# A change to a kernel

A Trainium2 kernel in Tile for eight cores. Each change is traced through the code before it is run; then its result is given, and at the end why.

## The inputs

From the reference program:

~~~python
D_MODEL = 2048
BATCH = 1
SEQ = 512
DEPTH = 1
HEAD_DIM = 64
N_Q_HEADS = 16
N_KV_HEADS = 2
Q_PER_KV = N_Q_HEADS // N_KV_HEADS
ATTN_WIDTH = N_Q_HEADS * HEAD_DIM
KV_WIDTH = N_KV_HEADS * HEAD_DIM
WINDOW = 128
BLOCK = 128
ROPE_THETA = 10000.0
CONV_WIDTH = D_MODEL - ATTN_WIDTH
CONV_GROUPS = CONV_WIDTH // HEAD_DIM
SHORT_CONV_K = 3
MIX_WIDTH = ATTN_WIDTH + CONV_WIDTH
IN_WIDTH = ATTN_WIDTH + 2 * KV_WIDTH + 3 * CONV_WIDTH
D_FF = 5632
FFN_CONV_K = 3
LN_EPS = 1e-5
DEEPNORM_ALPHA = (2 * DEPTH) ** 0.25
DEEPNORM_BETA = (8 * DEPTH) ** -0.25
NEG_INF = -1e30
kernel_name = "hymba_swa_sink_shortconv_convffn_deepnorm"
_drawn_inputs = setup_float32
def setup_float32(seed: int = 0) -> dict:
    key = jax.random.key(0)
    ks = jax.random.split(key, 12)
    f32 = jnp.float32
    x = jax.random.normal(ks[0], (BATCH, SEQ, D_MODEL), f32)
    w_in = jax.random.normal(ks[1], (DEPTH, D_MODEL, IN_WIDTH), f32) * D_MODEL ** -0.5
    attn_sinks = jax.random.normal(ks[2], (DEPTH, N_Q_HEADS), f32) * 0.5
    short_conv_w = jax.random.normal(ks[3], (DEPTH, SHORT_CONV_K, CONV_WIDTH), f32) * SHORT_CONV_K ** -0.5
    w_out = jax.random.normal(ks[4], (DEPTH, MIX_WIDTH, D_MODEL), f32) * (MIX_WIDTH ** -0.5 * DEEPNORM_BETA)
    ln1_g = 1.0 + 0.02 * jax.random.normal(ks[5], (DEPTH, D_MODEL), f32)
    ln1_b = 0.02 * jax.random.normal(ks[6], (DEPTH, D_MODEL), f32)
    ffn_w_up = jax.random.normal(ks[7], (DEPTH, D_MODEL, 2 * D_FF), f32) * D_MODEL ** -0.5
    ffn_conv_w = jax.random.normal(ks[8], (DEPTH, FFN_CONV_K, 2 * D_FF), f32) * FFN_CONV_K ** -0.5
    ffn_w_down = jax.random.normal(ks[9], (DEPTH, D_FF, D_MODEL), f32) * (D_FF ** -0.5 * DEEPNORM_BETA)
    ln2_g = 1.0 + 0.02 * jax.random.normal(ks[10], (DEPTH, D_MODEL), f32)
    ln2_b = 0.02 * jax.random.normal(ks[11], (DEPTH, D_MODEL), f32)
    return {"x": x, "w_in": w_in, "attn_sinks": attn_sinks, "short_conv_w": short_conv_w,
            "w_out": w_out, "ln1_g": ln1_g, "ln1_b": ln1_b, "ffn_w_up": ffn_w_up,
            "ffn_conv_w": ffn_conv_w, "ffn_w_down": ffn_w_down, "ln2_g": ln2_g, "ln2_b": ln2_b}
def setup_float32(seed=0):
    import zlib
    import numpy as np
    out = dict(_drawn_inputs(seed))
    spreads = {}
    factors = {'attn_sinks': 22.813, 'ln2_g': 8.208, 'ln2_b': 8.33}
    for name, (base, spread) in spreads.items():
        noise = np.random.default_rng([zlib.crc32(name.encode()), seed]).standard_normal(out[name].shape)
        drawn = base * np.exp(spread * noise) if base else spread * noise
        out[name] = __import__('jax').numpy.asarray(drawn.astype(out[name].dtype))
    for name, factor in factors.items():
        out[name] = (out[name] * factor).astype(out[name].dtype)
    return out
def setup_inputs():
    return {k: jnp.asarray(v).astype(jnp.bfloat16) for k, v in setup_float32(0).items()}
~~~

## The kernel

This version passes the check below.

~~~python
import numpy as np
import ml_dtypes
from concourse import bass, mybir
BF = mybir.dt.bfloat16
F32 = mybir.dt.float32
OP = mybir.AluOpType
AF = mybir.ActivationFunctionType
ALL = ("core_a", "core_b", "hbm")
ALPHA = 2.0 ** 0.25
EPS = 1e-5
NEG = -1e30
H = 256
def input_shard_spec():
    return {
        "w_out": (None, None, ALL),
        "ffn_w_down": (None, None, ALL),
        "short_conv_w": (None, None, ALL),
        "attn_sinks": (None, ALL),
    }
def _constants():
    mats = np.zeros((128, 4, 128), np.float32)
    mats[:, 0, :] = np.eye(128)
    for b in (0, 64):
        for i in range(32):
            mats[b + 32 + i, 1, b + i] = -1.0
            mats[b + i, 1, b + 32 + i] = 1.0
    for i in range(64):
        mats[i, 2, i] = 1.0
        mats[i, 2, 64 + i] = 1.0
    for b in (0, 64):
        for i in range(32):
            mats[32 + i, 3, b + i] = -1.0
            mats[i, 3, b + 32 + i] = 1.0
    inv = 10000.0 ** (-np.arange(32, dtype=np.float64) / 32)
    ang = np.arange(512, dtype=np.float64)[None, :] * inv[:, None]
    trig = np.stack([np.tile(np.cos(ang), (4, 1)), np.tile(np.sin(ang), (4, 1))], 1)
    return mats.astype(ml_dtypes.bfloat16), trig.astype(np.float32).astype(ml_dtypes.bfloat16)
def kernel(tc, ins, outs):
    nc = tc.nc
    PE, V, A, G, SP = nc.tensor, nc.vector, nc.scalar, nc.gpsimd, nc.sync
    x, w_in, w_up, w_dn = ins["x"], ins["w_in"], ins["ffn_w_up"], ins["ffn_w_down"]
    cw = ins["ffn_conv_w"]
    out = outs[0]
    mats_np, trig_np = _constants()
    mats_d = nc.inline_tensor(mats_np, name="c_mats")
    trig_d = nc.inline_tensor(trig_np, name="c_trig")
    from contextlib import ExitStack
    with ExitStack() as es:
        pp = es.enter_context(tc.sbuf_pool(name="pp", bufs=1))
        wp = es.enter_context(tc.sbuf_pool(name="wp", bufs=1))
        tp = es.enter_context(tc.sbuf_pool(name="tp", bufs=2))
        ps = es.enter_context(tc.psum_pool(name="ps", bufs=8))
        KB = 1024
        def bank(shape, dt, name):
            return ps.tile(shape, dt, tag="b", name=name)
        xin = wp.tile([128, 4, 2048], BF, name="xin", offset=0)
        xT = wp.tile([128, 16, 512], BF, name="xT", offset=16 * KB)
        wi = [wp.tile([128, 16, 128], BF, name=f"wi{i}", offset=(32 + 4 * i) * KB) for i in range(5)]
        HW = H + 2
        hR = [[wp.tile([128, 8, HW], BF, name=f"hR{h}{j}", offset=52 * KB + (2 * h + j) * 4160) for j in range(2)] for h in range(2)]
        mR = [pp.tile([128, 8 * 130], F32, name=f"mR{i}") for i in range(4)]
        mRv = [[mR[h * 2 + p][:].bitcast(BF)[:, 0 : 8 * H].rearrange("p (r f) -> p r f", r=8) for p in range(2)] for h in range(2)]
        oRf = [t[:].rearrange("p (r f) -> p r f", r=8) for t in mR]
        oRv = [t[:].bitcast(BF).rearrange("p (r f) -> p r f", r=8) for t in mR]
        aR = [[pp.tile([128, 8, H], BF, name=f"aR{h}{j}") for j in range(5)] for h in range(2)]
        aHt = pp.tile([128, 8, H], BF, name="aHt")
        aH = [aHt[64 * h : 64 * h + 64, :, :] for h in range(2)]
        aHc = [pp.tile([128, 4, H], BF, name=f"aHc{h}") for h in range(2)]
        sR = [pp.tile([128, 8, 4], F32, name=f"sR{h}") for h in range(2)]
        recv = [m for m in mR] + [t for r in hR for t in r] + [t for r in aR for t in r] + [aHt] + sR
        mats = pp.tile([128, 3, 128], BF, name="mats")
        identt = pp.tile([128, 128], BF, name="identt")
        trig = pp.tile([128, 2, 512], BF, name="trig")
        mask = pp.tile([128, 2, 256], BF, name="mask")
        wo = pp.tile([128, 16, 256], BF, name="wo")
        wuA = [pp.tile([128, 16, 256], BF, name=f"wuA{s}") for s in range(2)]
        KB0 = 9
        wuB0 = pp.tile([128, KB0, 960], BF, name="wuB0")
        xoT = pp.tile([128, 2, 512], BF, name="xoT")
        xoG = pp.tile([128, 2, 512], BF, name="xoG")
        vrows = pp.tile([64, 128], BF, name="vrows")
        vw = pp.tile([6, 2, 3, 128], BF, name="vw")
        vec = pp.tile([128, 72], F32, name="vec")
        gown = pp.tile([128, 4], F32, name="gown")
        sink = pp.tile([128, 2], F32, name="sink")
        sinkb = pp.tile([128, 2], BF, name="sinkb")
        kr = pp.tile([128, 640], BF, name="kr")
        vtok = pp.tile([128, 4, 64], BF, name="vtok")
        chs = pp.tile([128, 514], BF, name="chs")
        ones = pp.tile([128, 128], BF, name="ones")
        mhalf = pp.tile([128, 2], F32, name="mhalf")
        epst = pp.tile([128, 1], F32, name="epst")
        stc = pp.tile([128, 11, 2], F32, name="stc")
        pidv = V.partition_id()
        pida = A.partition_id()
        kvR = aHt
        kvs = pp.tile([128, 256], BF, name="kvs")
        pidp = PE.partition_id()
        ident = identt[:]
        es.enter_context(tc.manual_schedule(engines={mybir.EngineType.PE, mybir.EngineType.Pool, mybir.EngineType.SP, mybir.EngineType.DVE, mybir.EngineType.Activation}))
        def after(d, e):
            tc.add_manual_dep(d.ins, e.ins.name, mybir.DependencyInfo(mybir.DependencyClass.Sync, mybir.DependencyReason.DATA), reason="pace")
        paced = []
        def pace(o, i):
            d = SP.dma_start(out=o, in_=i)
            if len(paced) >= 2:
                after(d, paced[-2])
            paced.append(d)
            return d
        V.memset(ones[:], 1.0)
        V.memset(vrows[32:64, :], 0.0)
        V.memset(vw[:], 0.0)
        G.memset(identt[:], 1.0)
        G.affine_select(out=identt[:], in_=identt[:], pattern=[[1, 128]], compare_op=OP.is_equal, fill=0.0, base=0, channel_multiplier=-1)
        def load_x(h, f0, f1):
            SP.dma_start(out=xin[:, 2 * h : 2 * h + 2, f0:f1], in_=x[0, h * H : (h + 1) * H, f0:f1].rearrange("(b p) f -> p b f", p=128))
        def load_wi(i, cols, k0, k1, fn):
            o = 0
            for c0, n in cols:
                fn(wi[i][:, k0:k1, o : o + n], w_in[0, k0 * 128 : k1 * 128, bass.ds(c0, n)].rearrange("(k p) f -> p k f", p=128))
                o += n
        def plain(o, i):
            SP.dma_start(out=o, in_=i)
        load_x(0, 0, 512)
        load_x(0, 512, 1024)
        pid = SP.partition_id()
        def cw_rows(t):
            SP.dma_start(out=vw[0:5, :, t, :], in_=cw3[t, :, bass.ds(pid * 704, 640)].rearrange("s (c f) -> c s f", c=5))
        cw3 = cw[0, :, :].rearrange("t (s f) -> t s f", s=2)
        for c in range(4):
            if c > 1:
                load_x(0, c * 512, c * 512 + 512)
            load_wi(1, [(pid * 128, 128)], 4 * c, 4 * c + 4, plain)
        SP.dma_start(out=sinkb[:], in_=ins["attn_sinks"][0, :].partition_broadcast(128))
        load_wi(2, [(pid * 128 + 2304, 128)], 0, 8, plain)
        SP.dma_start(out=vrows[32:35, :], in_=ins["short_conv_w"][0, :, :])
        load_wi(2, [(pid * 128 + 2304, 128)], 8, 16, plain)
        cw_rows(0)
        load_x(1, 0, 1024)
        SP.dma_start(out=vrows[0:16, :], in_=ins["ln1_g"][0, :].rearrange("(k f) -> k f", f=128))
        load_x(1, 1024, 2048)
        SP.dma_start(out=vrows[16:32, :], in_=ins["ln1_b"][0, :].rearrange("(k f) -> k f", f=128))
        SP.dma_start(out=mats[:], in_=mats_d[:, 1:4, :])
        load_wi(0, [((pid // 4) * 64 + 1024, 64)], 0, 16, plain)
        cw_rows(1)
        SP.dma_start(out=wi[0][:, :, 64:128], in_=w_in[0, :, bass.ds((pid // 4) * 64 + 1152, 64)].rearrange("(k p) f -> p k f", p=128))
        cw_rows(2)
        SP.dma_start(out=trig[:], in_=trig_d[:, :, :])
        SP.dma_start(out=vw[5:6, 0, :, :].rearrange("p t (s f) -> p (t s) f", s=2), in_=cw3[:, :, bass.ds(pid * 704 + 640, 64)].rearrange("t s f -> (t s) f"))
        for i, c0 in ((3, 3328), (4, 1280)):
            load_wi(i, [(pid * 128 + c0, 128)], 0, 8, pace)
            load_wi(i, [(pid * 128 + c0, 128)], 8, 16, pace)
        for q in range(2):
            pace(wo[:, q * 8 : q * 8 + 8, :], ins["w_out"][0, q * 1024 : q * 1024 + 1024, :].rearrange("(k p) f -> p k f", p=128))
        for q in range(2):
            for s in range(2):
                pace(wuA[s][:, q * 8 : q * 8 + 8, :], w_up[0, q * 1024 : q * 1024 + 1024, bass.ds(pid * 704 + 5632 * s, 256)].rearrange("(k p) f -> p k f", p=128))
        def load_wuB(t, k0, ka, kb):
            for s in range(2):
                pace(t[:, ka - k0 : kb - k0, s * 512 : s * 512 + 448], w_up[0, ka * 128 : kb * 128, bass.ds(pid * 704 + 5632 * s + 256, 448)].rearrange("(k p) f -> p k f", p=128))
        V.memset(kvs[:, 192:256], 0.0)
        V.memset(epst[:], EPS)
        V.memset(mhalf[:], -0.5)
        V.memset(kr[:, 0:128], 0.0)
        V.memset(chs[:, 0:2], 0.0)
        G.memset(mask[:], 0.0)
        G.memset(mask[:, 0, 0:128], NEG)
        G.affine_select(out=mask[:], in_=mask[:], pattern=[[0, 2], [1, 256]], compare_op=OP.is_gt, fill=NEG, base=0, channel_multiplier=-1)
        G.affine_select(out=mask[:], in_=mask[:], pattern=[[0, 2], [-1, 256]], compare_op=OP.is_ge, fill=NEG, base=128, channel_multiplier=1)
        dmy = pp.tile([128, 2], F32, name="dmy")
        A.activation(dmy[:], mhalf[:], AF.Exp)
        nsem = 1 + 4 + 6 + 12 + 4
        cc = es.enter_context(tc.collective(replica_groups=[list(range(8))], shared_outs=[t[:] for t in recv], sems=nsem))
        sem_i = [0]
        def gather(dst, src, acq):
            s = cc.sems[sem_i[0]]
            sem_i[0] += 1
            inc = cc.remote_dma_broadcast_einops(dst, src, remote_sem=s, repeat="R p f -> S p R f")
            cc.wait_inc(s, 16, acquire=[acq])
        def copy_to(eng, o, i):
            if eng is A:
                A.activation(o, i, AF.Copy)
            else:
                V.tensor_copy(o, i)
        def trc(h, c):
            t = bank([128, 4, H], BF, f"xt{h}{c}")
            for kk in range(4):
                for b in range(2):
                    PE.transpose(t[:, kk, b * 128 : b * 128 + 128], xin[:, 2 * h + b, (4 * c + kk) * 128 : (4 * c + kk + 1) * 128], ident)
            copy_to((V, A)[c % 2], xT[:, 4 * c : 4 * c + 4, h * H : (h + 1) * H], t[:])
        def proj_part(t, i, h, k0, k1):
            for k in range(k0, k1):
                PE.matmul(t[:], wi[i][:, k, :], xT[:, k, h * H : (h + 1) * H], start=(k == 0), stop=(k == 15))
        def proj(i, h):
            t = bank([128, H], F32, f"pj{i}{h}")
            for k in range(16):
                PE.matmul(t[:], wi[i][:, k, :], xT[:, k, h * H : (h + 1) * H], start=(k == 0), stop=(k == 15))
            return t
        def cosv(h):
            return trig[:, 0, h * H : (h + 1) * H]
        def sinv(h):
            return trig[:, 1, h * H : (h + 1) * H]
        def kv_send():
            t = bank([128, 128], F32, "kvp")
            q4 = pidp % 4
            for k in range(16):
                PE.matmul(t[:], wi[0][:, k, :], xT[:, k, bass.ds(q4 * 128, 128)], start=(k == 0), stop=(k == 15))
            kvb = tp.tile([128, 128], BF, tag="kvb", bufs=1)
            A.activation(kvb[:], t[:], AF.Copy)
            return kvb
        def kv_send2(kvb):
            kd = bank([128, 2, 128], F32, "kd")
            PE.matmul(kd[:, 0, :], mats[:, 1, :], kvb[:], start=True, stop=True)
            PE.matmul(kd[:, 1, :], mats[:, 2, :], kvb[:], start=True, stop=True)
            vt = bank([128, 128], BF, "vt")
            PE.transpose(vt[:], kvb[:], ident)
            A.activation(kvs[:, 128:192], vt[:, 64:128], AF.Copy)
            v4 = pidv % 4
            t1 = tp.tile([128, 128], BF, tag="k1", bufs=1)
            t2 = tp.tile([128, 128], BF, tag="k2", bufs=1)
            V.tensor_tensor(t1[:], kd[:, 0, :], trig[:, 0, bass.ds(v4 * 128, 128)], op=OP.mult)
            V.tensor_tensor(t2[:], kd[:, 1, :], trig[:, 1, bass.ds(v4 * 128, 128)], op=OP.mult)
            V.tensor_tensor(kvs[:, 0:128], t1[:], t2[:], op=OP.add)
            gather(kvR[:], kvs[:], kvR[:])
        def kv_recv():
            V.tensor_copy(kr[:, 128:640].rearrange("p (a b) -> p a b", a=4), kvR[:, bass.ds((pidv // 4) * 4, 4), 0:128])
            A.activation(vtok[:], kvR[:, bass.ds((pida // 4) * 4, 4), 128:192], AF.Copy)
        def q_cast(h, t):
            qb = tp.tile([128, H], BF, tag="qb")
            A.activation(qb[:], t[:], AF.Copy, scale=0.125)
            return qb
        def q_post(h, qb):
            qd = bank([128, H], F32, f"qd{h}")
            PE.matmul(qd[:], mats[:, 0, :], qb[:], start=True, stop=True)
            t1 = tp.tile([128, H], BF, tag="t1")
            t2 = tp.tile([128, H], BF, tag="t2")
            qr = tp.tile([128, H], BF, tag="qr")
            V.tensor_tensor(t1[:], qb[:], cosv(h), op=OP.mult)
            V.tensor_tensor(t2[:], qd[:], sinv(h), op=OP.mult)
            V.tensor_tensor(qr[:], t1[:], t2[:], op=OP.add)
            return qr
        def scores(h, qr):
            ss = wp.tile([128, 2, 2, 256], F32, name=f"ss{h}", offset=4 * KB * h)
            mx = tp.tile([128, 4], F32, tag="mx")
            for hd in range(2):
                sp = bank([128, 2, 256], F32, f"sp{h}{hd}")
                for b in range(2):
                    PE.matmul(sp[:, b, :], qr[hd * 64 : hd * 64 + 64, b * 128 : (b + 1) * 128],
                              kr[hd * 64 : hd * 64 + 64, (2 * h + b) * 128 : (2 * h + b) * 128 + 256], start=True, stop=True)
                for b in range(2):
                    V.tensor_tensor_reduce(out=ss[:, hd, b, :], in0=sp[:, b, :], in1=mask[:, h + b if h == 0 else 1, :],
                                           scale=1.0, scalar=sink[:, hd : hd + 1], op0=OP.add, op1=OP.max,
                                           accum_out=mx[:, hd * 2 + b : hd * 2 + b + 1])
            return ss, mx
        def softmax(h, ss, mx):
            ng = tp.tile([128, 4], F32, tag="ng")
            ek = tp.tile([128, 4], F32, tag="ek")
            sm = tp.tile([128, 4], F32, tag="sm")
            pu = wp.tile([128, 4, 256], BF, name=f"pu{h}", offset=(8 + 2 * h) * KB)
            V.tensor_scalar(ng[:], mx[:], -1.0, None, op0=OP.mult)
            for hd in range(2):
                for b in range(2):
                    u = hd * 2 + b
                    A.activation(pu[:, u, :], ss[:, hd, b, :], AF.Exp, bias=ng[:, u : u + 1], accum_out=sm[:, u : u + 1])
                A.activation(ek[:, 2 * hd : 2 * hd + 2], ng[:, 2 * hd : 2 * hd + 2], AF.Exp, bias=sink[:, hd : hd + 1])
            return pu, sm, ek
        def probs(pu, sm, ek):
            dn = tp.tile([128, 4], F32, tag="dn")
            V.tensor_tensor(dn[:], sm[:], ek[:], op=OP.add)
            rc = tp.tile([128, 4], F32, tag="rc")
            V.reciprocal(rc[:], dn[:])
            for u in range(4):
                V.tensor_scalar(pu[:, u, :], pu[:, u, :], rc[:, u : u + 1], None, op0=OP.mult)
            return pu
        def ptr(h, pn):
            pT = wp.tile([128, 8, 128], BF, name=f"pT{h}", offset=(12 + 2 * h) * KB)
            t = bank([128, 8, 128], BF, f"pt{h}")
            for u in range(4):
                for kb in range(2):
                    PE.transpose(t[:, u * 2 + kb, :], pn[:, u, kb * 128 : (kb + 1) * 128], ident)
            V.tensor_copy(pT[:, 0:4, :], t[:, 0:4, :])
            A.activation(pT[:, 4:8, :], t[:, 4:8, :], AF.Copy)
            return pT
        def pv(h, pT):
            o = bank([128, H], F32, f"pv{h}")
            for hd in range(2):
                for b in range(2):
                    kbs = [kb for kb in range(2) if 2 * h + b - 1 + kb >= 0]
                    for kb in kbs:
                        PE.matmul(o[hd * 64 : hd * 64 + 64, b * 128 : (b + 1) * 128], vtok[:, 2 * h + b - 1 + kb, :],
                                  pT[:, (hd * 2 + b) * 2 + kb, :], start=(kb == kbs[0]), stop=(kb == kbs[-1]))
            ma = tp.tile([128, H], BF, tag="ma")
            A.activation(ma[:], o[:], AF.Copy)
            gather(mRv[h][0], ma[:], mR[2 * h][:])
        def conv_c(h, t):
            cb = tp.tile([128, H], BF, tag="cb")
            A.activation(cb[:], t[:], AF.Copy)
            return cb
        def conv_h(h, t, cb):
            b0 = h * H
            V.tensor_tensor(chs[:, 2 + b0 : 2 + b0 + H], t[:], cb[:], op=OP.mult)
            y1 = tp.tile([128, H], BF, tag="y1", bufs=3)
            A.activation(y1[:], chs[:, 2 + b0 : 2 + b0 + H], AF.Copy, scale=vec[:, 70:71])
            return y1
        def conv_h2(h, y1):
            b0 = h * H
            y2 = tp.tile([128, H], BF, tag="y2", bufs=2)
            y3 = tp.tile([128, H], BF, tag="y2", bufs=2)
            V.scalar_tensor_tensor(y2[:], chs[:, 1 + b0 : 1 + b0 + H], vec[:, 69:70], y1[:], op0=OP.mult, op1=OP.add)
            V.scalar_tensor_tensor(y3[:], chs[:, b0 : b0 + H], vec[:, 68:69], y2[:], op0=OP.mult, op1=OP.add)
            return y3
        def conv_b(h, t, y3):
            mc = tp.tile([128, H], BF, tag="mc", bufs=2)
            V.tensor_tensor(mc[:], t[:], y3[:], op=OP.mult)
            gather(mRv[h][1], mc[:], mR[2 * h + 1][:])
        wm = bank([128, 128], F32, "warm")
        for i in range(22):
            PE.matmul(wm[:], ones[:], ones[:], start=True, stop=True)
        tq0 = bank([128, H], F32, "q0")
        trc(0, 0)
        trc(0, 1)
        proj_part(tq0, 1, 0, 0, 4)
        trc(0, 2)
        proj_part(tq0, 1, 0, 4, 8)
        trc(0, 3)
        proj_part(tq0, 1, 0, 8, 12)
        proj_part(tq0, 1, 0, 12, 16)
        qbA = q_cast(0, tq0)
        t = proj(2, 0)
        cbA = conv_c(0, t)
        for c in range(4):
            trc(1, c)
        kvb = kv_send()
        t = proj(1, 1)
        V.tensor_copy(sink[:], sinkb[:])
        kv_send2(kvb)
        qbB = q_cast(1, t)
        qrA = q_post(0, qbA)
        t = proj(2, 1)
        qrB = q_post(1, qbB)
        cbB = conv_c(1, t)
        A.activation(xoT[:], xT[:, bass.ds(pida * 2, 2), :], AF.Copy, scale=ALPHA)
        vp = bank([128, 128], BF, "vp")
        for i in range(6):
            PE.transpose(vp[:, i * 6 : i * 6 + 6], vw[:, i % 2, i // 2, :], identt[0:6, 0:6])
        PE.transpose(vp[:, 64:128], vrows[:], identt[0:64, 0:64])
        V.tensor_copy(vec[:, 0:36], vp[:, 0:36])
        V.tensor_copy(vec[:, 36:71], vp[:, 64:99])
        th = proj(3, 0)
        kv_recv()
        scA = scores(0, qrA)
        smA = softmax(0, *scA)
        scB = scores(1, qrB)
        y1A = conv_h(0, th, cbA)
        smB = softmax(1, *scB)
        th = proj(3, 1)
        pnA = probs(*smA)
        y3A = conv_h2(0, y1A)
        t = proj(4, 0)
        conv_b(0, t, y3A)
        pTA = ptr(0, pnA)
        y1B = conv_h(1, th, cbB)
        t = bank([128, H], F32, "pj41")
        proj_part(t, 4, 1, 0, 8)
        pv(0, pTA)
        pnB = probs(*smB)
        y3B = conv_h2(1, y1B)
        proj_part(t, 4, 1, 8, 16)
        conv_b(1, t, y3B)
        pTB = ptr(1, pnB)
        V.tensor_copy(gown[:, 0:2], vec[:, bass.ds(pidv * 2 + 36, 2)])
        V.tensor_copy(gown[:, 2:4], vec[:, bass.ds(pidv * 2 + 52, 2)])
        for j in range(2):
            V.tensor_scalar(xoG[:, j, :], xoT[:, j, :], gown[:, j : j + 1], None, op0=OP.mult)
        for j in range(2):
            V.tensor_scalar(hR[0][j][:, :, H : H + 1], vec[:, 36 + j : 52 : 2].rearrange("p (r o) -> p r o", o=1), -1.0, None, op0=OP.mult)
            V.tensor_copy(hR[0][j][:, :, H + 1 : H + 2], vec[:, 52 + j : 68 : 2].rearrange("p (r o) -> p r o", o=1))
        wd = wp.tile([128, 44, 256], BF, name="wd", offset=16 * KB)
        us = [wp.tile([128, 516], BF, name=f"us{c}", offset=16 * KB + 44 * 512 + c * 1056) for c in range(11)]
        x1o = wp.tile([128, 2, 512], BF, name="x1o", offset=50 * KB)
        for c in range(11):
            V.memset(us[c][:, 0:2], 0.0)
        last_mm = [None]
        def op_mm(t, h, j, p):
            for i in range(8):
                last_mm[0] = PE.matmul(t[:], wo[:, p * 8 + i, j * 128 : (j + 1) * 128], mRv[h][p][:, i, :], start=(p == 1 and i == 0), stop=(p == 0 and i == 7))
        def oproj(h, j, t):
            op_mm(t, h, j, 0)
            hg = tp.tile([128, H], BF, tag="hg")
            V.scalar_tensor_tensor(hg[:], t[:], gown[:, j : j + 1], xoG[:, j, h * H : (h + 1) * H], op0=OP.mult, op1=OP.add)
            gather(hR[h][j][:, :, 0:H], hg[:], hR[h][j][:])
            hb = tp.tile([128, H], BF, tag=f"hb{j}")
            V.tensor_tensor(hb[:], xoT[:, j, h * H : (h + 1) * H], t[:], op=OP.add)
            sq = tp.tile([128, H], BF, tag=f"sq{j}", bufs=1)
            A.activation(sq[:], hb[:], AF.Square)
            return hb, sq
        def stats(h, hs):
            t = bank([128, 4], F32, f"st{h}")
            for tb in range(2):
                for s in range(2):
                    for j in range(2):
                        PE.matmul(t[:, tb * 2 + s : tb * 2 + s + 1], hs[j][s][:, tb * 128 : (tb + 1) * 128], ones[:, 0:1], start=(j == 0), stop=(j == 1))
            sf = tp.tile([128, 4], F32, tag="sf")
            A.activation(sf[:], t[:], AF.Copy)
            gather(sR[h][:], sf[:], sR[h][:])
        def rstd_of(tot, n, tag):
            me = tp.tile([128, n, 2], F32, tag=tag + "me")
            V.tensor_scalar(me[:], tot, 1.0 / 2048, None, op0=OP.mult)
            m2 = tp.tile([128, n], F32, tag=tag + "m2")
            V.tensor_tensor(m2[:], me[:, :, 0], me[:, :, 0], op=OP.mult)
            va = tp.tile([128, n], F32, tag=tag + "va")
            V.scalar_tensor_tensor(va[:], me[:, :, 1], EPS, m2[:], op0=OP.add, op1=OP.subtract)
            rs = tp.tile([128, n], F32, tag=tag + "rs")
            G.tensor_tensor(rs[:], va[:], mhalf[:, 0:n], op=OP.pow)
            mr = tp.tile([128, n], F32, tag=tag + "mr")
            V.tensor_tensor(mr[:], me[:, :, 0], rs[:], op=OP.mult)
            return rs, mr
        def ln1_scale(h):
            tot = tp.tile([128, 2, 2], F32, tag="tot")
            V.tensor_reduce(tot[:].rearrange("p a b -> p (a b)"), sR[h][:].rearrange("p r c -> p c r"), axis=mybir.AxisListType.X, op=OP.add)
            rs, mr = rstd_of(tot[:], 2, "l1")
            dg = tp.tile([128, 4, 128], BF, tag="dg", bufs=1)
            for i, v in enumerate((rs, mr)):
                for tb in range(2):
                    V.tensor_scalar(dg[:, i * 2 + tb, :], ident, v[:, tb : tb + 1], None, op0=OP.mult)
            return dg
        def ln1_bc(h, dg):
            t = bank([128, 2, H], F32, f"bc{h}")
            for i in range(2):
                for tb in range(2):
                    PE.matmul(t[:, i, tb * 128 : (tb + 1) * 128], ones[:], dg[:, i * 2 + tb, :], start=True, stop=True)
            bc = tp.tile([128, 2, H], BF, tag="bc")
            V.tensor_copy(bc[:, 0, :], t[:, 0, :])
            A.activation(bc[:, 1, :], t[:, 1, :], AF.Copy)
            return bc
        def own_x1(h, bc, hs):
            for j in range(2):
                w = x1o[:, j, h * H : (h + 1) * H]
                V.tensor_tensor(w, hs[j][0][:], bc[:, 0, :], op=OP.mult)
                V.tensor_tensor(w, w, bc[:, 1, :], op=OP.subtract)
                V.tensor_scalar(w, w, gown[:, j : j + 1], gown[:, 2 + j : 3 + j], op0=OP.mult, op1=OP.add)
        KO = [r * 2 + j for j in range(2) for r in range(8)]
        def wslice(c, k):
            s, j = divmod(c, 5)
            if c < 10 and j < 2:
                return wuA[s][:, k, j * 128 : j * 128 + 128]
            t, kk = (wuB0, k) if k < KB0 else (wuB1, k - KB0)
            o = 384 if c == 10 else s * 512 + (j - 2) * 128
            return t[:, kk, o : o + 128]
        def up_mm(c, h):
            n = HW if h == 0 else H
            t = bank([128, HW], F32, f"up{h}{c}")
            for i, k in enumerate(KO):
                PE.matmul(t[:, 0:n], wslice(c, k), hR[h][k % 2][:, k // 2, 0:n], start=(i == 0), stop=(i == 15))
            return t
        def cvec(c, tap):
            i = tap * 12 + (5 if c == 10 else c if c < 5 else c + 1)
            return vec[:, i : i + 1]
        pend = []
        va_of = {}
        def flush_a():
            if pend:
                c, h, v0 = pend[0]
                b0 = h * H
                v1 = tp.tile([128, H], BF, tag="y2", bufs=2)
                V.scalar_tensor_tensor(v1[:], us[c][:, 1 + b0 : 1 + b0 + H], cvec(c, 1), v0[:], op0=OP.mult, op1=OP.add)
                pend[0] = (c, h, v1)
        def flush_b():
            if not pend:
                return
            c, h, v1 = pend.pop()
            b0 = h * H
            v2 = tp.tile([128, H], BF, tag="y1", bufs=3)
            V.scalar_tensor_tensor(v2[:], us[c][:, b0 : b0 + H], cvec(c, 0), v1[:], op0=OP.mult, op1=OP.add)
            sa = tp.tile([128, H], BF, tag="qb")
            if c < 5:
                A.activation(sa[:], v2[:], AF.Silu)
                va_of[h] = sa
            elif c < 10:
                at = tp.tile([128, H], BF, tag="ma")
                V.tensor_tensor(at[:], va_of[h][:], v2[:], op=OP.mult)
                gather(aR[h][c - 5][:], at[:], aR[h][c - 5][:])
            else:
                A.activation(sa[64:128, :], v2[0:64, :], AF.Silu)
                att = tp.tile([128, H], BF, tag="mc", bufs=2)
                at = att[64 * h : 64 * h + 64, :]
                V.tensor_tensor(at, sa[64:128, :], v2[64:128, :], op=OP.mult)
                gather(aH[h], at, aH[h])
        def conv_u(c, h, t, bc):
            b0 = h * H
            if h == 0:
                V.tensor_copy(stc[:, c, :], t[:, H : H + 2])
            z = tp.tile([128, H], BF, tag="t1")
            m = tp.tile([128, H], BF, tag="t2")
            v0 = tp.tile([128, H], BF, tag="qr")
            u = us[c][:, 2 + b0 : 2 + b0 + H]
            A.activation(m[:], bc[:, 1, :], AF.Identity, scale=stc[:, c, 0:1], bias=stc[:, c, 1:2])
            V.tensor_tensor(z[:], t[:, 0:H], bc[:, 0, :], op=OP.mult)
            flush_a()
            V.tensor_tensor(u, z[:], m[:], op=OP.add)
            A.activation(v0[:], u, AF.Copy, scale=cvec(c, 2))
            flush_b()
            pend.append((c, h, v0))
        def half_copy(h):
            av = aH[h].rearrange("p (i e) f -> p e i f", e=2)
            V.tensor_copy(aHc[h][0:64, :, :], av[:, 0, :, :])
            V.tensor_copy(aHc[h][64:128, :, :], av[:, 1, :, :])
        tA = [bank([128, H], F32, f"opA{j}") for j in range(2)]
        op_mm(tA[0], 0, 0, 1)
        pv(1, pTB)
        A.activation(dmy[:], mhalf[:], AF.Silu)
        op_mm(tA[1], 0, 1, 1)
        hsA = [oproj(0, j, tA[j]) for j in range(2)]
        tB = [bank([128, H], F32, f"opB{j}") for j in range(2)]
        op_mm(tB[0], 1, 0, 1)
        op_mm(tB[1], 1, 1, 1)
        stats(0, hsA)
        hsB = [oproj(1, j, tB[j]) for j in range(2)]
        wuB1 = wp.tile([128, 16 - KB0, 960], BF, name="wuB1", offset=0)
        after(tc_first := SP.dma_start(out=wuB0[:, 0:5, 0:448], in_=w_up[0, 0:640, bass.ds(pid * 704 + 256, 448)].rearrange("(k p) f -> p k f", p=128)), last_mm[0])
        paced.append(tc_first)
        pace(wuB0[:, 0:5, 512:960], w_up[0, 0:640, bass.ds(pid * 704 + 5632 + 256, 448)].rearrange("(k p) f -> p k f", p=128))
        load_wuB(wuB0, 0, 5, 9)
        load_wuB(wuB1, KB0, KB0, 13)
        load_wuB(wuB1, KB0, 13, 16)
        for r in range(8):
            pace(wd[:, r * 5 : r * 5 + 5, :], w_dn[0, r * 704 : r * 704 + 640, :].rearrange("(j p) f -> p j f", p=128))
        wdv = w_dn[0, :, :].rearrange("(i e q) f -> e q i f", i=4, e=2)
        for e in range(2):
            pace(wd[e * 64 : e * 64 + 64, 40:44, :], wdv[e, 640:704, :, :])
        ta = up_mm(0, 0)
        dgA = ln1_scale(0)
        stats(1, hsB)
        tg = up_mm(5, 0)
        bcA = ln1_bc(0, dgA)
        conv_u(0, 0, ta, bcA)
        ta = up_mm(1, 0)
        conv_u(5, 0, tg, bcA)
        dgB = ln1_scale(1)
        tg = up_mm(6, 0)
        bcB = ln1_bc(1, dgB)
        conv_u(1, 0, ta, bcA)
        conv_u(6, 0, tg, bcA)
        for c in (0, 5, 1, 6):
            t = up_mm(c, 1)
            conv_u(c, 1, t, bcB)
        for j in range(2, 5):
            for c in (j, 5 + j):
                t = up_mm(c, 0)
                conv_u(c, 0, t, bcA)
            if j == 2:
                for w in (wuB0, wuB1):
                    V.tensor_copy(w[:, :, 448:512], w[:, :, 896:960])
        for h in range(2):
            t = up_mm(10, h)
            conv_u(10, h, t, (bcA, bcB)[h])
        own_x1(0, bcA, hsA)
        for j in range(2, 5):
            for c in (j, 5 + j):
                t = up_mm(c, 1)
                conv_u(c, 1, t, bcB)
            if j == 2:
                own_x1(1, bcB, hsB)
                half_copy(0)
            if j == 3:
                half_copy(1)
        flush_a()
        flush_b()
        A.activation(dmy[:], epst[:].to_broadcast([128, 2]), AF.Sqrt)
        x1t = wp.tile([128, 4, 256], BF, name="x1t", offset=13 * KB + 512)
        xp = bank([128, 4, 256], BF, "x1ps")
        for tb in range(4):
            for j in range(2):
                PE.transpose(xp[:, tb, j * 128 : (j + 1) * 128], x1o[:, j, tb * 128 : (tb + 1) * 128], ident)
        A.activation(x1t[:], xp[:], AF.Copy)
        gb = wp.tile([128, 2, 2048], BF, name="gb", offset=52 * KB)
        SP.dma_start(out=gb[:, 0, :], in_=ins["ln2_g"][0, :].partition_broadcast(128))
        SP.dma_start(out=gb[:, 1, :], in_=ins["ln2_b"][0, :].partition_broadcast(128))
        def down(tb):
            h, o0 = tb // 2, (tb % 2) * 128
            t = bank([128, 256], F32, f"dn{tb}")
            n = 0
            for j in range(5):
                for r in range(8):
                    PE.matmul(t[:], aR[h][j][:, r, o0 : o0 + 128], wd[:, r * 5 + j, :], start=(n == 0), stop=False)
                    n += 1
            for i in range(4):
                PE.matmul(t[:], aHc[h][:, i, o0 : o0 + 128], wd[:, 40 + i, :], start=False, stop=(i == 3))
            of = tp.tile([128, 130], F32, tag="ho")
            o = of[:].bitcast(BF)
            V.scalar_tensor_tensor(o[:, 0:256], x1t[:, tb, :], ALPHA, t[:], op0=OP.mult, op1=OP.add, accum_out=of[:, 128:129])
            sq = tp.tile([128, 256], BF, tag="cb")
            A.activation(sq[:], o[:, 0:256], AF.Square, accum_out=of[:, 129:130])
            gather(oRf[tb], of[:], mR[tb][:])
        def ln2_stats(tb):
            tot = tp.tile([128, 2], F32, tag="tot2")
            V.tensor_reduce(tot[:], oRf[tb][:, :, 128:130].rearrange("p r c -> p c r"), axis=mybir.AxisListType.X, op=OP.add)
            m2 = tp.tile([128, 1], F32, tag="l2m2")
            V.tensor_scalar(m2[:], tot[:, 0:1], tot[:, 0:1], 1.0 / 2048, op0=OP.mult, op1=OP.mult)
            va = tp.tile([128, 1], F32, tag="l2va")
            V.tensor_scalar(va[:], tot[:, 1:2], m2[:, 0:1], 0.0, op0=OP.subtract, op1=OP.max)
            sd = tp.tile([128, 1], F32, tag="l2sd")
            A.activation(sd[:], va[:], AF.Sqrt, bias=epst[:, 0:1], scale=1.0 / 2048)
            me = tp.tile([128, 1], F32, tag="l2me")
            V.tensor_scalar(me[:], tot[:, 0:1], 1.0 / 2048, None, op0=OP.mult)
            rs = tp.tile([128, 1], F32, tag="l2rs")
            V.reciprocal(rs[:], sd[:])
            nb = tp.tile([128, 1], F32, tag="l2nb")
            V.scalar_tensor_tensor(nb[:], me[:], -1.0, rs[:], op0=OP.mult, op1=OP.mult)
            return me, rs, nb
        stg = {}
        def ln2_z(eng, tb, r0, r1, me, rs, nb):
            if tb not in stg:
                stg[tb] = wp.tile([128, 8, 256], BF, name=f"so{tb}", offset=(60 + 4 * (tb % 2)) * KB + 256)
            y = stg[tb][:, r0:r1, :]
            if eng is V:
                V.tensor_scalar(y, oRv[tb][:, r0:r1, 0:256], me[:, 0:1], rs[:, 0:1], op0=OP.subtract, op1=OP.mult)
            else:
                A.activation(y, oRv[tb][:, r0:r1, 0:256], AF.Identity, scale=rs[:, 0:1], bias=nb[:, 0:1])
        def ln2_gb(eng, tb, r0, r1):
            y = stg[tb][:, r0:r1, :]
            n = r1 - r0
            gg, bb = [gb[:, i, r0 * 256 : r1 * 256].rearrange("p (r f) -> p r f", r=n) for i in range(2)]
            eng.tensor_tensor(y, y, gg, op=OP.mult)
            eng.tensor_tensor(y, y, bb, op=OP.add)
        def ln2_store(tb, r0, r1):
            SP.dma_start(out=out[0, tb * 128 : (tb + 1) * 128, r0 * 256 : r1 * 256], in_=stg[tb][:, r0:r1, :].rearrange("p r f -> p (r f)"))
        def ln2_piece(eng, tb, r0, r1, m):
            ln2_z(eng, tb, r0, r1, *m)
            ln2_gb(V, tb, r0, r1)
            ln2_store(tb, r0, r1)
        down(0)
        down(1)
        m = ln2_stats(0)
        ln2_piece(A, 0, 0, 4, m)
        ln2_piece(A, 0, 4, 8, m)
        m = ln2_stats(1)
        down(2)
        ln2_piece(A, 1, 0, 4, m)
        ln2_piece(A, 1, 4, 8, m)
        m = ln2_stats(2)
        ln2_piece(V, 2, 0, 2, m)
        down(3)
        ln2_piece(A, 2, 2, 5, m)
        ln2_piece(A, 2, 5, 8, m)
        m = ln2_stats(3)
        ln2_z(A, 3, 7, 8, *m)
        ln2_gb(G, 3, 7, 8)
        ln2_piece(V, 3, 0, 2, m)
        ln2_piece(A, 3, 2, 4, m)
        ln2_piece(A, 3, 4, 7, m)
        ln2_store(3, 7, 8)
~~~

## The check

Each version is built for the chip and then run in the instruction-level simulator with its race detector on. The run must end, and the outputs must be finite and agree with the reference within bounds. A version can fail by a data race, a semaphore race, a deadlock, NaN or inf, wrong values, a read of memory that it has not written, or a refusal by the build. The simulator fills memory that was never written with NaN and refuses most reads of bytes that still belong to an earlier tile. Tile gives a tile its slot at its first write; tiles of one tag take their slots in the order in which the code first writes them, while other ready work may be reordered; a deadlock over slots is found when the kernel is built. The race detector takes semaphore waits and drains, with what follows from them, as order. Queue order serves between TensorE's matmuls and transposes, except in the row-tile case below; on another engine it does not order a compute instruction's write after an earlier compute instruction's read, whatever the distance. It also counts as data races, when nothing orders them, two engines on one PSUM bank and 32-partition quadrant, reads included; two matmuls from different row tiles of one tiling mode into one bank and quadrant; and two Pool instructions in which different Q7 cores both read or both write the same 16 partitions, the cores being counted from each operand's start partition. A wait on an engine's compute instruction covers its earlier compute instructions. Most reads of SBUF or PSUM bytes last written under another tensor's name are refused, padding included.

## Change 1, to the kernel above

~~~diff
--- before.py
+++ after.py
@@ -91,13 +91,13 @@
         mhalf = pp.tile([128, 2], F32, name="mhalf")
         epst = pp.tile([128, 1], F32, name="epst")
         stc = pp.tile([128, 11, 2], F32, name="stc")
+        kvR = aHt
+        kvs = pp.tile([128, 256], BF, name="kvs")
+        ident = identt[:]
+        es.enter_context(tc.manual_schedule(engines={mybir.EngineType.PE, mybir.EngineType.Pool, mybir.EngineType.SP, mybir.EngineType.DVE, mybir.EngineType.Activation}))
+        pidp = PE.partition_id()
         pidv = V.partition_id()
         pida = A.partition_id()
-        kvR = aHt
-        kvs = pp.tile([128, 256], BF, name="kvs")
-        pidp = PE.partition_id()
-        ident = identt[:]
-        es.enter_context(tc.manual_schedule(engines={mybir.EngineType.PE, mybir.EngineType.Pool, mybir.EngineType.SP, mybir.EngineType.DVE, mybir.EngineType.Activation}))
         def after(d, e):
             tc.add_manual_dep(d.ins, e.ins.name, mybir.DependencyInfo(mybir.DependencyClass.Sync, mybir.DependencyReason.DATA), reason="pace")
         paced = []
@@ -123,12 +123,13 @@
             SP.dma_start(out=o, in_=i)
         load_x(0, 0, 512)
         load_x(0, 512, 1024)
+        load_x(0, 1024, 1536)
         pid = SP.partition_id()
         def cw_rows(t):
             SP.dma_start(out=vw[0:5, :, t, :], in_=cw3[t, :, bass.ds(pid * 704, 640)].rearrange("s (c f) -> c s f", c=5))
         cw3 = cw[0, :, :].rearrange("t (s f) -> t s f", s=2)
         for c in range(4):
-            if c > 1:
+            if c > 2:
                 load_x(0, c * 512, c * 512 + 512)
             load_wi(1, [(pid * 128, 128)], 4 * c, 4 * c + 4, plain)
         SP.dma_start(out=sinkb[:], in_=ins["attn_sinks"][0, :].partition_broadcast(128))
@@ -240,38 +241,41 @@
             V.tensor_tensor(qr[:], t1[:], t2[:], op=OP.add)
             return qr
         def scores(h, qr):
-            ss = wp.tile([128, 2, 2, 256], F32, name=f"ss{h}", offset=4 * KB * h)
-            mx = tp.tile([128, 4], F32, tag="mx")
+            sps = []
             for hd in range(2):
                 sp = bank([128, 2, 256], F32, f"sp{h}{hd}")
                 for b in range(2):
                     PE.matmul(sp[:, b, :], qr[hd * 64 : hd * 64 + 64, b * 128 : (b + 1) * 128],
                               kr[hd * 64 : hd * 64 + 64, (2 * h + b) * 128 : (2 * h + b) * 128 + 256], start=True, stop=True)
-                for b in range(2):
-                    V.tensor_tensor_reduce(out=ss[:, hd, b, :], in0=sp[:, b, :], in1=mask[:, h + b if h == 0 else 1, :],
-                                           scale=1.0, scalar=sink[:, hd : hd + 1], op0=OP.add, op1=OP.max,
-                                           accum_out=mx[:, hd * 2 + b : hd * 2 + b + 1])
-            return ss, mx
-        def softmax(h, ss, mx):
-            ng = tp.tile([128, 4], F32, tag="ng")
-            ek = tp.tile([128, 4], F32, tag="ek")
-            sm = tp.tile([128, 4], F32, tag="sm")
-            pu = wp.tile([128, 4, 256], BF, name=f"pu{h}", offset=(8 + 2 * h) * KB)
-            V.tensor_scalar(ng[:], mx[:], -1.0, None, op0=OP.mult)
-            for hd in range(2):
-                for b in range(2):
-                    u = hd * 2 + b
-                    A.activation(pu[:, u, :], ss[:, hd, b, :], AF.Exp, bias=ng[:, u : u + 1], accum_out=sm[:, u : u + 1])
-                A.activation(ek[:, 2 * hd : 2 * hd + 2], ng[:, 2 * hd : 2 * hd + 2], AF.Exp, bias=sink[:, hd : hd + 1])
-            return pu, sm, ek
-        def probs(pu, sm, ek):
-            dn = tp.tile([128, 4], F32, tag="dn")
-            V.tensor_tensor(dn[:], sm[:], ek[:], op=OP.add)
-            rc = tp.tile([128, 4], F32, tag="rc")
-            V.reciprocal(rc[:], dn[:])
-            for u in range(4):
-                V.tensor_scalar(pu[:, u, :], pu[:, u, :], rc[:, u : u + 1], None, op0=OP.mult)
-            return pu
+                sps.append(sp)
+            return sps
+        sm_t = {}
+        def smx_a(h, hd, sp):
+            if hd == 0:
+                sm_t[h] = [wp.tile([128, 2, 2, 256], F32, name=f"ss{h}", offset=4 * KB * h),
+                           wp.tile([128, 4, 256], BF, name=f"pu{h}", offset=(8 + 2 * h) * KB)]
+                for tag in ("mx", "ng", "ek", "sm", "dn"):
+                    w = tp.tile([128, 4], F32, tag=tag, name=tag)
+                    sm_t[h].append(w)
+            ss, pu, mx, ng, ek, sm, dn = sm_t[h]
+            u = slice(2 * hd, 2 * hd + 2)
+            for b in range(2):
+                V.tensor_tensor_reduce(out=ss[:, hd, b, :], in0=sp[:, b, :], in1=mask[:, h + b if h == 0 else 1, :],
+                                       scale=1.0, scalar=sink[:, hd : hd + 1], op0=OP.add, op1=OP.max,
+                                       accum_out=mx[:, hd * 2 + b : hd * 2 + b + 1])
+            V.tensor_scalar(ng[:, u], mx[:, u], -1.0, None, op0=OP.mult)
+            for b in range(2):
+                i = hd * 2 + b
+                A.activation(pu[:, i, :], ss[:, hd, b, :], AF.Exp, bias=ng[:, i : i + 1], accum_out=sm[:, i : i + 1])
+            A.activation(ek[:, u], ng[:, u], AF.Exp, bias=sink[:, hd : hd + 1])
+        def smx_b(h, hd):
+            ss, pu, mx, ng, ek, sm, dn = sm_t[h]
+            u = slice(2 * hd, 2 * hd + 2)
+            V.tensor_tensor(dn[:, u], sm[:, u], ek[:, u], op=OP.add)
+            V.reciprocal(dn[:, u], dn[:, u])
+            for b in range(2):
+                i = hd * 2 + b
+                V.tensor_scalar(pu[:, i, :], pu[:, i, :], dn[:, i : i + 1], None, op0=OP.mult)
         def ptr(h, pn):
             pT = wp.tile([128, 8, 128], BF, name=f"pT{h}", offset=(12 + 2 * h) * KB)
             t = bank([128, 8, 128], BF, f"pt{h}")
@@ -313,6 +317,10 @@
             mc = tp.tile([128, H], BF, tag="mc", bufs=2)
             V.tensor_tensor(mc[:], t[:], y3[:], op=OP.mult)
             gather(mRv[h][1], mc[:], mR[2 * h + 1][:])
+        last_mm = [None]
+        def op_mm(t, h, j, p):
+            for i in range(8):
+                last_mm[0] = PE.matmul(t[:], wo[:, p * 8 + i, j * 128 : (j + 1) * 128], mRv[h][p][:, i, :], start=(p == 1 and i == 0), stop=(p == 0 and i == 7))
         wm = bank([128, 128], F32, "warm")
         for i in range(22):
             PE.matmul(wm[:], ones[:], ones[:], start=True, stop=True)
@@ -330,13 +338,15 @@
         cbA = conv_c(0, t)
         for c in range(4):
             trc(1, c)
+        t = proj(1, 1)
+        qbB = q_cast(1, t)
         kvb = kv_send()
-        t = proj(1, 1)
         V.tensor_copy(sink[:], sinkb[:])
+        t = bank([128, H], F32, "c1")
+        proj_part(t, 2, 1, 0, 4)
         kv_send2(kvb)
-        qbB = q_cast(1, t)
         qrA = q_post(0, qbA)
-        t = proj(2, 1)
+        proj_part(t, 2, 1, 4, 16)
         qrB = q_post(1, qbB)
         cbB = conv_c(1, t)
         A.activation(xoT[:], xT[:, bass.ds(pida * 2, 2), :], AF.Copy, scale=ALPHA)
@@ -347,27 +357,37 @@
         V.tensor_copy(vec[:, 0:36], vp[:, 0:36])
         V.tensor_copy(vec[:, 36:71], vp[:, 64:99])
         th = proj(3, 0)
+        y1A = conv_h(0, th, cbA)
+        y3A = conv_h2(0, y1A)
         kv_recv()
-        scA = scores(0, qrA)
-        smA = softmax(0, *scA)
-        scB = scores(1, qrB)
-        y1A = conv_h(0, th, cbA)
-        smB = softmax(1, *scB)
         th = proj(3, 1)
-        pnA = probs(*smA)
-        y3A = conv_h2(0, y1A)
-        t = proj(4, 0)
-        conv_b(0, t, y3A)
-        pTA = ptr(0, pnA)
+        spA = scores(0, qrA)
+        spB = scores(1, qrB)
         y1B = conv_h(1, th, cbB)
-        t = bank([128, H], F32, "pj41")
-        proj_part(t, 4, 1, 0, 8)
+        smx_a(0, 0, spA[0])
+        smx_a(0, 1, spA[1])
+        y3B = conv_h2(1, y1B)
+        smx_a(1, 0, spB[0])
+        smx_b(0, 0)
+        tbA = proj(4, 0)
+        conv_b(0, tbA, y3A)
+        smx_a(1, 1, spB[1])
+        smx_b(0, 1)
+        tbB = proj(4, 1)
+        conv_b(1, tbB, y3B)
+        smx_b(1, 0)
+        pTA = ptr(0, sm_t[0][1])
+        smx_b(1, 1)
+        tA = [bank([128, H], F32, f"opA{j}") for j in range(2)]
+        tB = [bank([128, H], F32, f"opB{j}") for j in range(2)]
+        op_mm(tA[0], 0, 0, 1)
         pv(0, pTA)
-        pnB = probs(*smB)
-        y3B = conv_h2(1, y1B)
-        proj_part(t, 4, 1, 8, 16)
-        conv_b(1, t, y3B)
-        pTB = ptr(1, pnB)
+        pTB = ptr(1, sm_t[1][1])
+        op_mm(tA[1], 0, 1, 1)
+        pv(1, pTB)
+        A.activation(dmy[:], mhalf[:], AF.Silu)
+        op_mm(tB[0], 1, 0, 1)
+        op_mm(tB[1], 1, 1, 1)
         V.tensor_copy(gown[:, 0:2], vec[:, bass.ds(pidv * 2 + 36, 2)])
         V.tensor_copy(gown[:, 2:4], vec[:, bass.ds(pidv * 2 + 52, 2)])
         for j in range(2):
@@ -380,10 +400,6 @@
         x1o = wp.tile([128, 2, 512], BF, name="x1o", offset=50 * KB)
         for c in range(11):
             V.memset(us[c][:, 0:2], 0.0)
-        last_mm = [None]
-        def op_mm(t, h, j, p):
-            for i in range(8):
-                last_mm[0] = PE.matmul(t[:], wo[:, p * 8 + i, j * 128 : (j + 1) * 128], mRv[h][p][:, i, :], start=(p == 1 and i == 0), stop=(p == 0 and i == 7))
         def oproj(h, j, t):
             op_mm(t, h, j, 0)
             hg = tp.tile([128, H], BF, tag="hg")
@@ -505,17 +521,10 @@
             av = aH[h].rearrange("p (i e) f -> p e i f", e=2)
             V.tensor_copy(aHc[h][0:64, :, :], av[:, 0, :, :])
             V.tensor_copy(aHc[h][64:128, :, :], av[:, 1, :, :])
-        tA = [bank([128, H], F32, f"opA{j}") for j in range(2)]
-        op_mm(tA[0], 0, 0, 1)
-        pv(1, pTB)
-        A.activation(dmy[:], mhalf[:], AF.Silu)
-        op_mm(tA[1], 0, 1, 1)
         hsA = [oproj(0, j, tA[j]) for j in range(2)]
-        tB = [bank([128, H], F32, f"opB{j}") for j in range(2)]
-        op_mm(tB[0], 1, 0, 1)
-        op_mm(tB[1], 1, 1, 1)
+        hsB = [oproj(1, 0, tB[0])]
         stats(0, hsA)
-        hsB = [oproj(1, j, tB[j]) for j in range(2)]
+        hsB.append(oproj(1, 1, tB[1]))
         wuB1 = wp.tile([128, 16 - KB0, 960], BF, name="wuB1", offset=0)
         after(tc_first := SP.dma_start(out=wuB0[:, 0:5, 0:448], in_=w_up[0, 0:640, bass.ds(pid * 704 + 256, 448)].rearrange("(k p) f -> p k f", p=128)), last_mm[0])
         paced.append(tc_first)
@@ -538,11 +547,12 @@
         conv_u(5, 0, tg, bcA)
         dgB = ln1_scale(1)
         tg = up_mm(6, 0)
+        conv_u(1, 0, ta, bcA)
+        t0 = up_mm(0, 1)
         bcB = ln1_bc(1, dgB)
-        conv_u(1, 0, ta, bcA)
         conv_u(6, 0, tg, bcA)
         for c in (0, 5, 1, 6):
-            t = up_mm(c, 1)
+            t = up_mm(c, 1) if c else t0
             conv_u(c, 1, t, bcB)
         for j in range(2, 5):
             for c in (j, 5 + j):
@@ -630,8 +640,8 @@
             ln2_gb(V, tb, r0, r1)
             ln2_store(tb, r0, r1)
         down(0)
+        m = ln2_stats(0)
         down(1)
-        m = ln2_stats(0)
         ln2_piece(A, 0, 0, 4, m)
         ln2_piece(A, 0, 4, 8, m)
         m = ln2_stats(1)
@@ -639,14 +649,15 @@
         ln2_piece(A, 1, 0, 4, m)
         ln2_piece(A, 1, 4, 8, m)
         m = ln2_stats(2)
+        down(3)
         ln2_piece(V, 2, 0, 2, m)
-        down(3)
         ln2_piece(A, 2, 2, 5, m)
         ln2_piece(A, 2, 5, 8, m)
         m = ln2_stats(3)
-        ln2_z(A, 3, 7, 8, *m)
-        ln2_gb(G, 3, 7, 8)
+        ln2_z(A, 3, 6, 8, *m)
+        for r in (6, 7):
+            ln2_gb(G, 3, r, r + 1)
         ln2_piece(V, 3, 0, 2, m)
         ln2_piece(A, 3, 2, 4, m)
-        ln2_piece(A, 3, 4, 7, m)
-        ln2_store(3, 7, 8)
+        ln2_store(3, 6, 8)
+        ln2_piece(A, 3, 4, 6, m)
~~~

### Trace

1. The hunks, in order.
 - Header: `kvR`, `kvs`, `ident` and the `manual_schedule` entry move above the three `partition_id()` calls.
 - Loads: `load_x(0, 1024, 1536)` moves ahead of `pid`; the loop now loads only c = 3.
 - Attention: `scores` returns score banks; `smx_a`/`smx_b` replace `softmax`/`probs`; tags mx, ng, ek, sm, dn; tag rc goes.
 - `op_mm` is defined earlier.
 - Projections: `q_cast(1, t)` and `proj(1, 1)` go before `kv_send`; bank "c1" is split around `kv_send2`.
 - Middle: conv, softmax, output-projection order rewritten; tags y1, y2, mc, ma, eight banks.
 - Old `op_mm` and `tA`/`tB` block removed.
 - `oproj(1, 0)` goes before `stats(0)`; tags hg, hb, sq.
 - `up_mm(0, 1)` goes before `ln1_bc(1)`.
 - Tail: `ln2_stats(0)` before `down(1)`, `down(3)` earlier, pieces of tb 3 recut.

2. Header and loads. Are the three ids defined before use? `pidp`, `pidv`, `pida` are used only inside functions called later, so yes. The x blocks 0:512, 512:1024 and 1024:1536 come first, then c = 3 loads 1536:2048. The four column blocks of half 0 are each loaded once.

3. Projection hunk. Bank "c1" is open across `kvp`'s successors `kd` and `vt` and `qd0`. Its accumulation has k = 0..3 with start at 0, then k = 4..15 with stop at 15. Each tile has its own bank, so no `first_mm` of another group can clear its bits; the Trainium skill's PSUM page says that clearing covers one whole bank and the written quadrants. Live at once are c1, kd, vt, qd0, well below 8. This closes.

4. Softmax pieces. For h = 0, hd = 0, `smx_a` writes ss[:, 0], mx[:, 0:2], ng[:, 0:2], pu[:, 0:2], sm[:, 0:2], ek[:, 0:2]; hd = 1 writes the other halves. `smx_b(h, hd)` reads columns `2*hd : 2*hd + 2`, which `smx_a(h, hd)` wrote earlier in every call order printed. `V.reciprocal(dn, dn)` is in place over equal patterns. Tags mx to dn have two slots and are used by h = 0 and h = 1 only: 2 tiles in 2 slots. Nothing is left unwritten.

5. Banks in the middle block. First writes run vp, pj30, pj31, spA0, spA1, spB0, spB1, pj40 (eight), then pj41 over vp, pt0 over pj30, opA0 over pj31, pv0 over spA0, pt1 over spA1, opA1 over spB0, pv1 over pj40, opB0 over spB1, opB1 over pj41. Does each replaced bank lose its last reader before the new writer in code order? vp is read by the two `vec` copies; pj30 by `conv_h(0)`; pj31 by `conv_h(1)`; sp banks by `smx_a`; pj40 and pj41 by `conv_b`. All of these stand earlier in the code. The bank rotation does not itself block.

6. Tag y2 in the middle block. `conv_h2` makes both `y2` and `y3` with `tag="y2", bufs=2`, so two slots hold four conv tiles over the two halves. Run it in the new order on the Vector queue:
 - `y3A = conv_h2(0, y1A)`: y2A is first written into slot 0; y3A into slot 1, reading y2A. After that y2A has no reader left and slot 0 can be freed.
 - `kv_recv()`'s copy, then `conv_h(1, ...)`'s product, `smx_a(0, 0)`, `smx_a(0, 1)`: none touches the tag.
 - `y3B = conv_h2(1, y1B)`: y2B is first written into slot 0. y3B needs a second slot. Slot 0 holds y2B, which is y3B's own input. Slot 1 holds y3A.

7. Who releases y3A? Its only reader is `V.tensor_tensor(mc[:], t[:], y3[:], op=OP.mult)` in `conv_b(0, tbA, y3A)`. That line now stands after `conv_h2(1, y1B)`, behind `smx_a(1, 0, spB[0])` and `smx_b(0, 0)`. It is also a Vector instruction. So the write of y3B waits for a release that depends on an instruction further down the same queue.

8. Could the old order have had the same shape? Before the change the sequence was `y3A = conv_h2(0, y1A)`, `conv_b(0, t, y3A)`, and only then `y3B = conv_h2(1, y1B)`. There y3A was consumed before y3B needed its slot. The two slots sufficed because of that order, and the diff leaves `bufs=2` in `conv_h2` as it was.

9. Could the later multiply be pulled ahead of y3B? `manual_schedule(engines={... mybir.EngineType.DVE ...})` names the Vector engine and is still entered before this block. Read by its name, the written order of that engine stands, so `conv_b(0)` cannot overtake. The printed lines give no explicit statement of what the call does; this is the one point on which the finding leans. With the order kept, the cycle is y3B's write → release of y3A → `conv_b(0)` multiply → y3B's write, with no external event that can break it.

10. Tag y1 beside it: three slots, y1A and y1B only; no pressure. Tag mc has two slots for two tiles.

11. Tag sq, with `bufs=1` for sq0 and sq1. Now `oproj(1, 0)` writes a second sq0 on the Scalar queue before the code reaches `stats(0, hsA)`, which reads the first. Is that another cycle? The reader is on TensorE, whose queue has the op_mm of `oproj(1, 0)` and then the stats matmuls. Those matmuls need hb and the first sq0 and sq1, all earlier on Vector and Scalar. TensorE waits for nothing behind the second Square, so it reads the first sq0 and releases it. This one clears, unlike y2.

12. LN1 and tail. Bank up01 now precedes bc1; st0 and opB1 have their readers in `stats(0, hsA)` and `oproj(1, 1)` earlier. `conv_u(1, 0)` precedes it and us[c] history is still written h = 0 before h = 1. In the tail, tb 3 covers 0:2, 2:4, 4:6, 6:8, all eight; the Pool rows 6 and 7 touch SBUF only and follow the Scalar write of 6:8. Nothing further is found. Gather count stays 1 + 4 + 6 + 12 + 4 = 27.

13. Weighing. The y2 cycle does not depend on timing: it is fixed by two slots and one in-order queue, and slot cycles are found when the kernel is built, ahead of any race or value check. All other places closed. The forecast is a deadlock over the y2 slots, with the remaining doubt on whether the Vector order is truly held.

Verdict before the run: it deadlocks (chance of passing: 5 in 100).

### Result

The version deadlocked.

~~~text
concourse.bass_interp.DeadlockException: Deadlock detected!
Tile y3_544 (needed by I-546, InstTensorScalarPtr from kernel.py::314) is waiting for a slot of tag 'y2' of pool 'tp' (bufs=2); all of that tag's slots are held by y2_543, y3_487.
If the tiles on a line above must be live at the same time, raise bufs= for their tag or give some of them another tag.
Core 0, ins I-554, InstCustomDveAnt from kernel.py::263 deadlocked waiting for instruction I-546, InstTensorScalarPtr from kernel.py::314 to start in instruction I-554
Core 0, ins I-555, InstCustomDveAnt from kernel.py::263 deadlocked waiting for instruction I-554, InstCustomDveAnt from kernel.py::263 to start in instruction I-555
Core 0, ins I-556, InstTensorScalarPtr from kernel.py::266 deadlocked waiting for instruction I-554, InstCustomDveAnt from kernel.py::263 to complete in instruction I-556
Core 0, ins I-556, InstTensorScalarPtr from kernel.py::266 deadlocked waiting for instruction I-555, InstCustomDveAnt from kernel.py::263 to complete in instruction I-556
Core 0, ins I-557, InstActivation from kernel.py::269 deadlocked waiting for instruction I-554, InstCustomDveAnt from kernel.py::263 to complete in instruction I-557
Core 0, ins I-557, InstActivation from kernel.py::269 deadlocked waiting for instruction I-556, InstTensorScalarPtr from kernel.py::266 to complete in instruction I-557
Core 0, ins I-558, InstActivation from kernel.py::269 deadlocked waiting for instruction I-556, InstTensorScalarPtr from kernel.py::266 to complete in instruction I-558
Core 0, ins I-558, InstActivation from kernel.py::269 deadlocked waiting for instruction I-555, InstCustomDveAnt from kernel.py::263 to complete in instruction I-558
Core 0, ins I-558, InstActivation from kernel.py::269 deadlocked waiting for instruction I-557, InstActivation from kernel.py::269 to start in instruction I-558
Core 0, ins I-559, InstActivation from kernels/tile_own_fd749bff288
~~~

## Trying a fix

Steps 6 and 7 found this: I-546 writes y3_544, the second half's y3, while y2_543 is its input and y3_487 awaits `conv_b(0, tbA, y3A)`. In the changed order these three tiles are live together; tag y1 already has three slots, so y3 moves there without added space.

~~~diff
--- before.py
+++ after.py
@@ -310,5 +310,5 @@
             b0 = h * H
             y2 = tp.tile([128, H], BF, tag="y2", bufs=2)
-            y3 = tp.tile([128, H], BF, tag="y2", bufs=2)
+            y3 = tp.tile([128, H], BF, tag="y1", bufs=3)
             V.scalar_tensor_tensor(y2[:], chs[:, 1 + b0 : 1 + b0 + H], vec[:, 69:70], y1[:], op0=OP.mult, op1=OP.add)
             V.scalar_tensor_tensor(y3[:], chs[:, b0 : b0 + H], vec[:, 68:69], y2[:], op0=OP.mult, op1=OP.add)
~~~

Tag y2 then serves y2A and y2B in the convolution. Tag y1 is first written as y1A, y3A, y1B, y3B: three slots hold the first three, and y3B takes the slot of y1A, whose reader, the write of y2A, stands earlier on Vector. The later v2 tiles follow `conv_b`, which frees both y3 tiles. No space is added. The remaining risk is a second fault, such as sq0 with its one slot, whose release by `stats(0, hsA)` comes later in the code. Chance of passing: 85 in 100.

The patched version passed the check.

The run confirms that y3 in tag y1 removes the slot cycle; the patched version was not run on a chip. The patch cures the fault for the check: the change's order and its overlap stay, and no space is added. It gives up the free third slot of y1, since y1A, y3A, y1B and y3B now share three. Tag sq0 was cleared only together with the whole version, not tested alone.

## Why change 1 failed

The deciding rule comes from the code and the message: a tile still to be read keeps its slot, and on an engine kept in its written order a reader that stands behind the write needing that slot can never free it. The kernel before the change ran `conv_b(0, t, y3A)` before `conv_h2(1, y1B)`, which protected the same two slots.

On a chip. The build stops while the instructions are being ordered, so no program exists and nothing reaches a chip.

The trace in hindsight. Steps 6 and 7 decided it, and they hold. Step 2 is wrong that the ids "are used only inside functions called later": `pida` also stands in the top-level `A.activation(xoT[:], ...)` and `pidv` in the top-level copies into `gown`, but both come after the definitions, so its answer holds. Step 10 counts tag y1 in the middle block; `v2` in `flush_b` takes it too, later, after `conv_b` has read both y3 tiles. Its count of two tiles for tag mc likewise holds for that block only: `att` in `flush_b` takes that tag later, after both `conv_b` calls. Step 12 calls the bank of `up_mm(0, 1)` up01, while `f"up{h}{c}"` names it up10; its claim about opB1 holds for that bank. Step 9 rested on a guess, "Read by its name, the written order of that engine stands", because the lines of `manual_schedule` are not printed; the message's waits for an earlier Vector instruction to start settle it. Step 11's clearing of tag sq was not settled by the failing run; the patched version leaves that order and tag unchanged, and it passed. The trace named no second fault, and none showed.

To carry over. When a change moves a producer ahead of the consumer of an earlier tile of the same tag on an engine kept in written order, count at each first write the tiles that cannot be released before it, because a reader is that write or can only run after it. Add the new tile and hold the sum against `bufs`. A tile whose readers can run without that write only delays it.
